# A change to a kernel

A Trainium2 kernel in raw Bass. Each change is traced through the code before it is run; then its result is given, and at the end why.

## The inputs

From the reference program:

~~~python
D_MODEL = 1024
BATCH = 1
SEQ = 256
DEPTH = 2
N_MIXERS = 3
CHUNK = 128
Q_BLOCK = 128
NORM_EPS = 1e-6
MEM_TOKENS = 256
MEM_HEADS = 4
MEM_HEAD_DIM = 128
MEM_WIDTH = MEM_HEADS * MEM_HEAD_DIM
GM_GROUPS = 8
GM_GROUP_DIM = 128
GM_WIDTH = GM_GROUPS * GM_GROUP_DIM
MLA_HEADS = 8
MLA_NOPE = 128
MLA_ROPE = 64
MLA_V = 128
MLA_Q_LORA = 768
MLA_KV_LORA = 256
ROPE_THETA = 10000.0
ML_HEADS = 4
ML_DV = 256
ML_DK = 128
CONV_K = 4
FF_DENSE = 2816
N_EXPERTS = 8
TOP_K = 2
FF_EXPERT = 1792
kernel_name = 'hybrid_gmlp_mla_mlstm_memory_moe_trunk'
~~~

The reference program's inputs, by name, type and shape:

~~~text
x: float32 [1, 256, 1024]
mem: float32 [1, 256, 1024]
positions: int32 [1, 256]
attn_norm: float32 [2, 1024]
mem_norm: float32 [2, 1024]
w_mem_kv: float32 [2, 1024, 1024]
ffn_norm: float32 [2, 1024]
final_norm: float32 [1024]
gm_w_in: float32 [1, 1024, 2560]
gm_v_norm: float32 [1, 1024]
gm_w_s: float32 [1, 8, 128, 128]
gm_b_s: float32 [1, 8, 128]
gm_w_out: float32 [1, 1536, 1024]
mla_w_in: float32 [1, 1024, 1600]
mla_q_norm: float32 [1, 768]
mla_w_uq: float32 [1, 768, 1536]
mla_kv_norm: float32 [1, 256]
mla_w_ukv: float32 [1, 256, 2048]
mla_w_out: float32 [1, 1536, 1024]
ml_w_in: float32 [0, 1024, 3592]
ml_conv_w: float32 [0, 4, 1024]
ml_conv_b: float32 [0, 1024]
ml_gate_b: float32 [0, 8]
ml_h_norm: float32 [0, 1024]
ml_w_out: float32 [0, 1536, 1024]
ff_w_gate: float32 [1, 1024, 2816]
ff_w_up: float32 [1, 1024, 2816]
ff_w_down: float32 [1, 2816, 1024]
moe_w_router: float32 [1, 1024, 8]
moe_b_router: float32 [1, 8]
moe_w_gate: float32 [1, 8, 1024, 1792]
moe_w_up: float32 [1, 8, 1024, 1792]
moe_w_down: float32 [1, 8, 1792, 1024]
~~~

## The kernel

This version passes the check below. Parts that the changes do not touch are left out, as marked.

~~~python
import numpy as np
import concourse.bass as bass
from concourse import mybir
from contextlib import ExitStack
F32 = mybir.dt.float32
F32R = mybir.dt.float32r
I32 = mybir.dt.int32
ALU = mybir.AluOpType
ACT = mybir.ActivationFunctionType
AX = mybir.AxisListType
P = 128
D = 1024
SEQ = 256
NT = SEQ // P
KD = D // P
MH = 4
MEMW = MH * P
GM = 1024
NG = GM // P
HEADS = 8
NOPE, ROPE = 128, 64
QK = NOPE + ROPE
QL, KVL = 768, 256
FF = 2816
FHALF = FF // 2
FB = FHALF // P
FCH = FHALF // 4
E = 8
FE = 1792
EB = FE // P
ECH = FE // 2
EN = ECH // 2
EPS = 1e-6
MEM_SCALE = float(P) ** -0.5
MLA_SCALE = float(QK) ** -0.5
NEG = -1e30
# ... lines 37 to 42 stand in the diff
def two_pi_parts():
    parts, rest = [], TWO_PI
# ... lines 45 to 50 left out
def build(nc, x, mem, positions, attn_norm, mem_norm, w_mem_kv, ffn_norm, final_norm,
# ... lines 52 to 58 left out
    def add(w, k0, k, c0, n):
        units.append((rows(w, k0, k, c0, n), k, n))
        return len(units) - 1
    def add_wide(w, c0):
        return [add(w, 0, 4, c0, 512), add(w, 4, 4, c0, 512)]
# ... lines 64 to 69 left out
    U_Q0 = [add(w, 0, KD, 2 * GM + c, 256) for c in (0, 256)]
    U_K0, U_V0 = add_kv(0)
    U_GV = [add_wide(w, GM + c) for c in (0, 512)]
    U_GU = [add_wide(w, c) for c in (0, 512)]
    U_O0 = add_out(gm_w_out[0])
    U_FF = []
    for h in range(2):
        gu = [(add(ff_w_gate[0], 0, KD, h * FHALF + c * FCH, FCH),
               add(ff_w_up[0], 0, KD, h * FHALF + c * FCH, FCH)) for c in range(4)]
# ... lines 79 to 87 stand in the diff
    U_OUT = (U_O0, U_O1)
    U_MOE = len(units)
# ... lines 90 to 93 left out
    def numbered(*jobs):
        first, n = {}, 0
        for name, count in jobs:
# ... lines 97 to 113 stand in the diff
    A_MOE = A_OF["experts"]
    T_OF = numbered(("x0", 4), ("mem0", 4), ("ws", 2), ("att0", 8), ("u", 4), ("fn0", 4),
                    ("fh0", 6), ("fh1", 6), ("mem1", 4), ("x1", 4), ("c", 4), ("att1", 7), ("rope", 3),
                    ("att1 last", 1), ("lat", 12), ("fn1", 4), ("experts", 0))
    T_X = [T_OF["x0"], T_OF["x1"]]
    T_MEM = [T_OF["mem0"], T_OF["mem1"]]
    T_WS, T_U = T_OF["ws"], T_OF["u"]
    T_FN = [T_OF["fn0"], T_OF["fn1"]]
    T_FH = [T_OF["fh0"], T_OF["fh1"]]
    T_C, T_ROPE = T_OF["c"], T_OF["rope"]
    T_MOE = T_OF["experts"]
    S_MEM = [0, 4]
    S_LAT = 8
    S_MOE = 14
    XN_OF = numbered(("x0", 4), ("mem0", 2), ("fn0", 4), ("mem1", 2), ("x1", 4), ("fn1", 4), ("final", NT))
    N_MEM, N_X, N_FN, N_CQ, N_CKV, N_FINAL = (0, 3), (1, 4), (2, 7), 5, 6, 8
    MEM_GROUPS = [(t, (2 * i, 2 * i + 1), SEQ) for t in range(NT) for i in range(2)]
# ... lines 131 to 139 left out
        def t_out(self, g):
            return self.t0 + 2 * g + 2 if g < self.n - 1 else self.last_out
    ctx = ExitStack()
    with ctx:
        def sb(name, shape, dt=F32):
            return ctx.enter_context(nc.sbuf_tensor(name, shape, dt))
        def sem(name):
            return ctx.enter_context(nc.semaphore(name))
# ... lines 148 to 161 left out
        kr = sb("kr", [P, 2, NT, P])
        kraw = sb("kraw", [P, NT, ROPE])
# ... lines 164 to 173 left out
        ssum = sb("ssum", [P, 9, 2])
        rstd = sb("rstd", [P, 9, 2])
# ... lines 176 to 183 left out
        wr = sb("wr", [P, KD, E])
# ... lines 185 to 192 left out
        A = [[ctx.enter_context(nc.psum_tensor(f"A{p}{t}", [P, 512], F32)) for t in range(2)]
             for p in range(2)]
        T = [ctx.enter_context(nc.psum_tensor(f"T{b}", [P, 512], F32)) for b in range(2)]
        S = [ctx.enter_context(nc.psum_tensor(f"S{b}", [P, 512], F32)) for b in range(2)]
        raw_full = [sem(f"raw_full{i}") for i in range(RAW)]
        hi_done = sem("hi_done")
        lo_done = sem("lo_done")
        used = sem("used")
        t_done, s_done = sem("t_done"), sem("s_done")
        mixed_done, route_mm, scat_done = sem("mixed_done"), sem("route_mm"), sem("scat_done")
# ... lines 203 to 209 stand in the diff
        consts = sem("consts")
        ssum_done = sem("ssum_done")
        rstd_done = sem("rstd_done")
        pool_step = sem("pool_step")
        xn_done = sem("xn_done")
        vss_done, vrs_done, vn_done = sem("vss_done"), sem("vrs_done"), sem("vn_done")
        max_done = sem("max_done")
        exp_done = sem("exp_done")
        prob_done = sem("prob_done")
        rope_ang, rope_cs, rope_done = sem("rope_ang"), sem("rope_cs"), sem("rope_done")
        kr_copied = sem("kr_copied")
        c_ready = sem("c_ready")
        rt_exp_in, rt_exp = sem("rt_exp_in"), sem("rt_exp")
        mask_done, route_done, moe_const = sem("mask_done"), sem("route_done"), sem("moe_const")
        sel_done = sem("sel_done")
# ... lines 225 to 230 left out
        xTv = [a[:, :].rearrange("p (k s) -> p k s", s=SEQ) for a in xT]
        wkv = [a[:, 0:FB * SEQ].rearrange("p (k s) -> p k s", s=SEQ) for a in wk]
# ... lines 233 to 236 left out
        xn = R1[:, :].rearrange("p (t d) -> p t d", t=NT)
        gu = xn
        lat = xn
        memt = R2[:, :].rearrange("p (t d) -> p t d", t=NT)
        gv = memt
        qn = R2[:, :].rearrange("p (h s) -> p h s", h=HEADS)
        xnT = R2[:, :].rearrange("p (k s) -> p k s", k=KD)
# ... lines 244 to 246 left out
        mq = R3[:, 2048:3072].rearrange("p (h s) -> p h s", h=MH)
# ... lines 248 to 260 left out
        junk, junk_v, junk_end = R3[:, 3072:4096], R3[:, 2048:3072], R1[:, 0:D]
        mem_heads = [Heads(MEM_GROUPS, S_MEM[i], T_OF[f"att{i}"], last, KD, mv)
                     for i, last in enumerate((T_OF["att0"] + 7, T_OF["att1 last"]))]
        lat_heads = Heads(LAT_GROUPS, S_LAT, T_OF["lat"], T_OF["lat"] + 11, 0, lv)
        def piece(ring, slots, u, i):
            k, n = shape_of(u)
            at, half = (u % slots) * UNIT, k * n // 2
# ... lines 268 to 272 left out
        def _(sp):
            def load(u, src):
                k, n = shape_of(u)
                at = (u % RAW) * UNIT
                if u >= RAW:
                    sp.wait_ge(lo_done, 2 * (u - RAW) + 2)
# ... lines 279 to 285 stand in the diff
            for u in range(1, U_MOE):
                load(u, units[u][0])
            def expert_loads(e, ve):
                for j in range(MU):
                    u = U_MOE + j
                    k, n = moe_shape[j]
                    if j < 8:
                        w = (moe_w_gate, moe_w_up)[j // 2 % 2]
                        k0, c0 = 4 * (j % 2), ECH * (j // 4)
                    else:
                        w, k0, c0 = moe_w_down, 7 * ((j - 8) // 2), 512 * (j % 2)
                    src = w[0, bass.ds(e, 1), k0 * P:(k0 + k) * P, c0:c0 + n]
                    at = (u % RAW) * UNIT
                    sp.wait_ge(lo_done, ve * (2 * MU) + 2 * (u - RAW) + 2)
# ... lines 300 to 314 left out
        def _(pe):
            def a_job(j):
                if j >= 2:
                    pe.wait_ge(a_free[j % 2], 2 * (j // 2))
                return A[j % 2]
# ... lines 320 to 338 left out
            def project(u, pair, acts, k0=0, first=True, final=True, before=None):
                k, n = shape_of(u)
                for kk in range(k):
                    if before and kk in before:
                        before[kk]()
                    split_ready(u, kk)
                    for t in range(NT):
                        last = three(pair[t][:, 0:n], [a[:, k0 + kk, t * P:(t + 1) * P] for a in acts],
                                     (part(hi, u, kk, 0, n), part(lo, u, kk, 0, n)),
                                     first and kk == 0, final and kk == k - 1)
                last.then_inc(used, 1)
            def project_T(u, out, acts, c0, first=True, late=()):
                k = shape_of(u)[0]
                for kk in range(k):
                    if kk == 4:
                        transposed(*late)
                    if first:
                        split_ready(u, kk)
# ... lines 357 to 365 stand in the diff
            def transposes(j, blocks):
# ... lines 367 to 370 left out
            def transposed(*jobs):
                for j in jobs:
                    pe.wait_ge(t_free[j % 2], 2 * (j // 2 + 1))
            def half_T(src, name, j0, half, parts=2):
                for t in range(NT):
                    pe.wait_ge(xn_done, XN_OF[name] + (2 * half + t + 1 if parts == 2 else t + 1))
                    transposes(j0 + 2 * half + t, [src[:, t, (4 * half + i) * P:(4 * half + i + 1) * P]
                                                   for i in range(4)])
            def attend(a, g, scores):
                if g + 1 < a.n:
                    t, hs, n = a.groups[g + 1]
                    bank = s_job(a.s0 + g + 1)
                    for i, hd in enumerate(hs):
                        last = scores(bank[:, i * n:(i + 1) * n], hd, t, n)
                    last.then_inc(s_done, 1)
                if 0 <= g < a.n:
                    pe.wait_ge(prob_done, a.s0 + g + 1)
                    transposes(a.t_prob(g), [PP[:, g % 2, i * P:(i + 1) * P] for i in range(4)])
                if g >= 1:
                    t, hs, n = a.groups[g - 1]
                    transposed(a.t_prob(g - 1))
                    bank = t_job(a.t_out(g - 1))
                    nk = n // P
                    for i, hd in enumerate(hs):
                        for b in range(nk):
                            at = (i * nk + b) * P
                            last = nc.tensor.matmul(bank[:, i * P:(i + 1) * P],
                                                    a.values[:, b, hd * P:(hd + 1) * P],
                                                    PPT[:, (g - 1) % 2, at:at + P],
                                                    start=b == 0, stop=b == nk - 1)
                    last.then_inc(t_done, 1)
# ... lines 402 to 404 left out
            def lat_scores(out, hd, t, n):
                nc.tensor.matmul(out, qn[:, hd, t * P:(t + 1) * P], kn[:, hd, 0:n],
                                 start=True, stop=False)
                return nc.tensor.matmul(out, qrT[:, hd // 2, t * P:(t + 1) * P],
# ... lines 409 to 415 stand in the diff
                    stages[i]()
# ... lines 417 to 423 stand in the diff
            half_T(xn, "x0", T_X[0], 0)
            half_T(xn, "x0", T_X[0], 1)
# ... lines 426 to 430 left out
            pe.wait_ge(ws_in, 16)
# ... lines 432 to 436 left out
            pair = a_job(A_V[0])
            for n, u in enumerate(U_V0):
                project(u, pair, wkv, 4 * n, n == 0, n == 1)
            att = mem_heads[0]
            for i in range(2):
                pair = a_job(A_GV + i)
# ... lines 443 to 451 left out
            pair = a_job(A_GU)
            project(U_GU[0][0], pair, xTv, 0, True, False)
# ... lines 454 to 479 stand in the diff
            transposed(T_FN[0], T_FN[0] + 1)
            for hf in range(2):
                gu_units, down_units = U_FF[hf]
                j0, tj = A_FF[hf], T_FH[hf]
                def hidden_T(i, b0, nb, chunks, t0=0):
                    j = j0 + 2 * chunks - 1
                    pe.wait_ge(a_free[j % 2], 2 * (j // 2 + 1))
                    for t in range(NT):
                        transposes(tj + 2 * i + t, [fhid[:, t, (b0 + b) * P:(b0 + b + 1) * P]
                                                    for b in range(nb)])
                for c in range(4):
                    project(gu_units[c][0], a_job(j0 + 2 * c), xTv,
                            before={4: second_half_T} if hf == 0 and c == 0 else None)
# ... lines 493 to 496 left out
                    project(gu_units[c][1], a_job(j0 + 2 * c + 1), xTv)
                for c in range(4):
# ... lines 499 to 510 stand in the diff
            pair = a_job(A_V[1])
            project(U_V1[0], pair, xTv, 0, True, False)
            half_T(xn, "x1", T_X[1], 0)
# ... lines 514 to 534 stand in the diff
            for i in range(4):
                u, pair = U_UQ[i], a_job(A_UQ + i)
# ... lines 537 to 547 left out
                last.then_inc(used, 1)
# ... lines 549 to 553 left out
            def keys_values(i):
# ... lines 555 to 565 left out
                last.then_inc(used, 1)
# ... lines 567 to 574 left out
            for j in (A_UKV, A_UKV + 1):
                emptied(j)
# ... lines 577 to 606 stand in the diff
            mask = rt[:, 0]
            nc.tensor.matmul(pair[0][:, 0:E], tris[:, :], mask[:, 0, :], start=True, stop=True)
# ... lines 609 to 613 left out
            def gather(tj, it):
                for b in range(2):
                    pe.wait_ge(t_free[(tj + b) % 2], it * 8 + 2 * ((tj + b) // 2))
                    bank = T[(tj + b) % 2]
                    for i in range(4):
                        d = 4 * b + i
                        n = 0
                        for src in (xs[1], xs[0]):
                            for t in range(NT):
                                last = nc.tensor.matmul(bank[:, i * P:(i + 1) * P],
                                                        src[:, t, d * P:(d + 1) * P],
                                                        sel[:, t * P:(t + 1) * P], start=n == 0, stop=n == 3)
                                n += 1
                    last.then_inc(t_done, 1)
# ... lines 628 to 683 left out
            with pe.Fori(0, rounds) as ve:
                U = U_MOE
# ... lines 686 to 705 left out
                for j in (t1 + 4, t1 + 5):
# ... lines 707 to 713 stand in the diff
        @block.scalar
        def _(act):
            def act_copy(out, in_):
                return nc.scalar.activation(out, in_, ACT.Copy)
            def split(u, it=0):
                act.wait_ge(raw_full[u % RAW], it * (16 * MU // RAW) + 16 * (u // RAW + 1))
                if u >= SPLIT:
                    act.wait_ge(used, it * MU + u - SPLIT + 1)
                for i in range(2):
                    act_copy(piece(hi, SPLIT, u, i), piece(raw, RAW, u, i)).then_inc(hi_done, 1)
            def square_sums(n, src, n_cols=D, c0=0, scratch=junk):
                for t in range(NT):
                    if n or t:
                        act.wait_ge(ssum_done, 2 * n + t)
                    nc.scalar.activation(scratch[:, 0:n_cols], src[:, t, c0:c0 + n_cols], ACT.Square,
                                         accum_out=ssum[:, n, t:t + 1]).then_inc(ssum_done, 1)
# ... lines 730 to 734 left out
            def half_hi(j0, acts, half):
                for t in range(NT):
                    t_hi(j0 + 2 * half + t, acts[0][:, 4 * half:4 * half + 4, t * P:(t + 1) * P])
            def two_heads(u, j, out):
                act.wait_ge(used, u + 1)
                act_copy(out, A[j % 2][0][:, :].rearrange("p (h s) -> p h s", h=2)
                         ).then_inc(a_free[j % 2], 2)
# ... lines 742 to 768 left out
            def scaled(n, t):
                return rstd[:, n, t:t + 1]
            act.dma_start(wsr, gm_w_s[0].rearrange("g t s -> t g s")).then_inc(ws_in, 16)
# ... lines 772 to 776 left out
            act.dma_start(wr[:, :, :], moe_w_router[0].rearrange("(k p) e -> p k e", p=P)).then_inc(rout_in, 16)
# ... lines 778 to 780 left out
            half_hi(T_X[0], xTv, 1)
# ... lines 782 to 792 stand in the diff
                split(U_K0[i] + 2)
            def memory_values(layer, us):
                split(us[0] + 2)
                j = A_V[layer]
                act.wait_ge(used, us[1] + 1)
                act_copy(mv[:, 0, :], A[j % 2][0][:, :]).then_inc(a_free[j % 2], 1)
            memory_values(0, U_V0)
            split(U_V0[1] + 2)
            att = mem_heads[0]
            act.wait_ge(rstd_done, N_X[0] + 1)
            def gelu(u, j, dst, i):
                act.wait_ge(used, u + 1)
                for t in range(NT):
                    nc.scalar.activation(dst[:, t, i * 512:(i + 1) * 512], A[j % 2][t][:, :], ACT.Gelu,
                                         scale=scaled(N_X[0], t)).then_inc(a_free[j % 2], 1)
# ... lines 808 to 814 left out
            split(U_GU[0][0] + 2)
            attend(att, 4, mem_scale(0))
# ... lines 817 to 823 stand in the diff
                    t_hi(T_U + 2 * b + t, xTv[0][:, 4 * b:4 * b + 4, t * P:(t + 1) * P])
            def residual_in(j0):
# ... lines 826 to 836 stand in the diff
            square_sums(N_FN[0], h)
            half_hi(T_FN[0], xTv, 1)
            split(c1 + 2)
            act.wait_ge(rstd_done, N_FN[0] + 1)
            for hf in range(2):
                gu_units, down_units = U_FF[hf]
                j0, tj = A_FF[hf], T_FH[hf]
# ... lines 844 to 846 left out
                for c in range(4):
                    g, u = gu_units[c]
                    act.wait_ge(used, g + 1)
# ... lines 850 to 853 left out
                    for t in range(NT):
                        nc.scalar.activation(fsilu[:, t, :], A[j % 2][t][:, 0:FCH], ACT.Silu,
                                             scale=scaled(N_FN[0], t)).then_inc(a_free[j % 2], 1)
                    if c >= 2:
                        hidden_hi(c - 2, 4 * (c - 2), 4)
                    split(g + 2)
# ... lines 860 to 865 stand in the diff
                        nc.scalar.activation(cs[:, :, :, :], cs[:, :, :, :], ACT.Sin).then_inc(rope_cs, 1)
# ... lines 867 to 874 stand in the diff
            square_sums(N_X[1], h)
# ... lines 876 to 880 left out
            act.wait_ge(used, U_V1[1] + 1)
            j = A_V[1]
            act_copy(mv[:, 0, :], A[j % 2][0][:, :]).then_inc(a_free[j % 2], 1)
# ... lines 884 to 906 stand in the diff
                act.wait_ge(used, u + 1)
                act_copy(qn[:, 2 * i:2 * i + 2, :], A[j % 2][0][:, :].rearrange("p (h s) -> p h s", h=2)
# ... lines 909 to 911 left out
            def keys_values(i):
                u, j = U_UKV[i], A_UKV + 2 * i
                act.wait_ge(used, u + 1)
# ... lines 915 to 917 left out
                act_copy(lv[:, 0, i * 512:(i + 1) * 512], A[j % 2][0][:, :]).then_inc(a_free[j % 2], 1)
# ... lines 919 to 929 left out
            att = lat_heads
            attend(att, -1, lat_scale)
            keys_values(1)
# ... lines 933 to 940 stand in the diff
            def router_in(half):
# ... lines 942 to 956 left out
            def gathered_hi(tj, it):
                for b in range(2):
                    j = tj + b
                    act.wait_ge(t_done, it * 8 + j + 1)
                    act_copy(xg[0][:, b * 512:(b + 1) * 512], T[j % 2][:, :]).then_inc(t_free[j % 2], 1)
# ... lines 962 to 983 left out
            with act.Fori(0, rounds) as ve:
# ... lines 985 to 1000 left out
                split(U + 9, ve)
# ... lines 1002 to 1016 stand in the diff
            def step(ins):
# ... lines 1018 to 1020 left out
            def split(u, it=0):
                for i in range(2):
                    dve.wait_ge(hi_done, it * (2 * MU) + 2 * u + i + 1)
                    nc.vector.tensor_tensor(piece(lo, SPLIT, u, i), piece(raw, RAW, u, i),
                                            piece(hi, SPLIT, u, i).bitcast(F32), ALU.subtract
                                            ).then_inc(lo_done, 1)
            def normalise(n, src, dst, gain):
                dve.wait_ge(rstd_done, n + 1)
                for t in range(NT):
                    nc.vector.scalar_tensor_tensor(dst[:, t, :], src[:, t, :], rstd[:, n, t:t + 1],
                                                   gain[:, :], ALU.mult, ALU.mult).then_inc(xn_done, 1)
# ... lines 1032 to 1044 left out
            def half_lo(j0, acts, half):
                for t in range(NT):
                    hi_part, lo_part = [a[:, 4 * half:4 * half + 4, t * P:(t + 1) * P] for a in acts]
                    t_lo(j0 + 2 * half + t, lo_part, hi_part)
# ... lines 1049 to 1075 left out
            def mem_stage(layer, g, u):
                maxima(mem_heads[layer], g, lambda t: qscale[:, layer, t:t + 1], False)
                if u:
                    split(u)
                probabilities(mem_heads[layer], g)
# ... lines 1081 to 1083 left out
            def memory_values(layer, us):
                j = A_V[layer]
                dve.wait_ge(used, us[1] + 1)
                nc.vector.tensor_copy(mv[:, 1, :], A[j % 2][1][:, :]).then_inc(a_free[j % 2], 1)
            def add_residual(j, c0, n, u):
                dve.wait_ge(used, u + 1)
                for t in range(NT):
                    nc.vector.tensor_tensor(h[:, t, c0:c0 + n], A[j % 2][t][:, 0:n], h[:, t, c0:c0 + n],
                                            ALU.add).then_inc(a_free[j % 2], 1)
# ... lines 1093 to 1100 stand in the diff
            half_lo(T_X[0], xTv, 1)
            split(1)
            dve.wait_ge(gb1_first, 16)
# ... lines 1104 to 1111 stand in the diff
            for i in range(2):
                j = T_WS + i
# ... lines 1114 to 1130 left out
            for t in range(NT):
# ... lines 1132 to 1134 left out
                if t == 0:
                    step(red)
# ... lines 1137 to 1142 stand in the diff
                v = gv[:, t, :].rearrange("p (g c) -> p g c", g=NG)
# ... lines 1144 to 1157 stand in the diff
                    u_g = gu[:, :, g * P:(g + 1) * P]
                    mixed = A[j % 2][i // 2][:, (i % 2) * SEQ:(i % 2 + 1) * SEQ]
# ... lines 1160 to 1174 stand in the diff
            add_residual(A_OUT[0], 0, 512, c0)
            added(A_OUT[0])
# ... lines 1177 to 1208 left out
            for hf in range(2):
# ... lines 1210 to 1215 left out
                for c in range(4):
# ... lines 1217 to 1220 left out
                    dve.wait_ge(used, u + 1)
                    jg, ju = j0 + 2 * c, j0 + 2 * c + 1
                    dve.wait_ge(a_free[jg % 2], 2 * (jg // 2 + 1))
                    for t in range(NT):
                        nc.vector.scalar_tensor_tensor(fhid[:, t, c * FCH:(c + 1) * FCH],
                                                       A[ju % 2][t][:, 0:FCH], rstd[:, N_FN[0], t:t + 1],
                                                       fsilu[:, t, :], ALU.mult, ALU.mult
                                                       ).then_inc(a_free[ju % 2], 1)
# ... lines 1229 to 1234 stand in the diff
                        dve.wait_ge(mem2_in, 16)
                        normalise(N_MEM[1], memt, memt, GB1)
# ... lines 1237 to 1244 stand in the diff
            times_gain(0, GB2)
            times_gain(1, GB2)
# ... lines 1247 to 1249 left out
            half_lo(T_X[1], wkv, 0)
            memory_values(1, U_V1)
# ... lines 1252 to 1264 stand in the diff
                for n, c0, c1 in ((N_CQ, 0, QL), (N_CKV, QL, D)):
                    last = nc.vector.scalar_tensor_tensor(lat[:, t, c0:c1], lat[:, t, c0:c1],
                                                          rstd[:, n, t:t + 1], GB1[:, c0:c1],
# ... lines 1268 to 1283 stand in the diff
                for i, (a, b) in enumerate(((x1, c), (x2, s_), (x2, c), (x1, s_))):
                    step(nc.vector.tensor_tensor(scratch[i], a, b, ALU.mult))
# ... lines 1286 to 1312 left out
            def keys_values(i):
                u, j = U_UKV[i], A_UKV + 2 * i
                dve.wait_ge(used, u + 1)
# ... lines 1316 to 1326 left out
            keys_values(1)
# ... lines 1328 to 1334 stand in the diff
            dve.wait_ge(gb1_in, 80)
# ... lines 1336 to 1354 left out
            for t in range(NT):
                last = nc.vector.scalar_tensor_tensor(lg[:, t, :], A[j % 2][t][:, 0:E],
# ... lines 1357 to 1400 left out
            def gathered_lo(tj, it):
                for b in range(2):
                    j, cols = tj + b, slice(b * 512, (b + 1) * 512)
                    dve.wait_ge(t_free[j % 2], it * 8 + 2 * (j // 2) + 1)
                    nc.vector.tensor_tensor(xg[1][:, cols], T[j % 2][:, :], xg[0][:, cols].bitcast(F32),
                                            ALU.subtract).then_inc(t_free[j % 2], 1)
# ... lines 1407 to 1440 left out
            with dve.Fori(0, rounds) as ve:
# ... lines 1442 to 1450 left out
                dve.wait_ge(t_done, ve * 8 + t1 + 2)
# ... lines 1452 to 1457 left out
                split(U + 9, ve)
# ... lines 1459 to 1466 stand in the diff
            output_lo(1, rounds)
# ... lines 1468 to 1549 left out
~~~

## The check

Each version is built for the chip and then run in the instruction-level simulator with its race detector on. The run must end, and the outputs must be finite and agree with the reference within bounds. A version can fail by a data race, a semaphore race, a deadlock, NaN or inf, wrong values, a read of memory that it has not written, or a refusal by the build. The simulator fills memory that was never written with NaN and refuses most reads of bytes that still belong to an earlier tile. The race detector takes semaphore waits and drains, with what follows from them, as order. Queue order serves between TensorE's matmuls and transposes, except in the row-tile case below; on another engine it does not order a compute instruction's write after an earlier compute instruction's read, whatever the distance. It also counts as data races, when nothing orders them, two engines on one PSUM bank and 32-partition quadrant, reads included; two matmuls from different row tiles of one tiling mode into one bank and quadrant; and two Pool instructions in which different Q7 cores both read or both write the same 16 partitions, the cores being counted from each operand's start partition. A wait on an engine's compute instruction covers its earlier compute instructions. Most reads of SBUF or PSUM bytes last written under another tensor's name are refused, padding included.

## Change 1, to the kernel above

~~~diff
--- before.py
+++ after.py
@@ -37,6 +37,7 @@
 MAGIC = 12582912.0
 TWO_PI = 2 * np.pi
 CAT = KD + MH
+C_CHUNKS = ((0, 384), (384, 352), (736, 352))
 OUT_ROWS = (KD, 0, 4)
 UNIT = 3584
 RAW, SPLIT = 3, 2
@@ -79,9 +80,8 @@
         U_FF.append((gu, [add(ff_w_down[0], h * FB, FB, c * 256, 256) for c in range(4)]))
     U_K1, U_V1 = add_kv(1)
     w = mla_w_in[0]
-    U_C = [add_wide(w, c) for c in (0, 512)]
+    U_C = [add(w, 0, KD, c0, n) for c0, n in C_CHUNKS]
     U_Q1 = [add(w, 0, KD, QL + KVL + ROPE + c, 256) for c in (0, 256)]
-    U_KR = add(w, 0, KD, QL + KVL, ROPE)
     U_UQ = [add(mla_w_uq[0], 0, QL // P, c * 2 * QK, 2 * QK) for c in range(4)]
     U_UKV = [add(mla_w_ukv[0], 0, KVL // P, c * 1024, 1024) for c in range(2)]
     U_O1 = add_out(mla_w_out[0])
@@ -97,17 +97,17 @@
             first[name] = n
             n += count
         return first
-    A_OF = numbered(("q0", 2), ("k0", 2), ("v0", 1), ("gv", 2), ("gu", 2), ("mix", 2), ("out0", 2),
-                    ("ff0", 12), ("ff1", 12), ("k1", 2), ("v1", 1), ("c", 2), ("q1", 2), ("kr", 1),
+    A_OF = numbered(("q0", 2), ("k0", 2), ("v0", 1), ("gv", 2), ("gu", 4), ("out0", 2),
+                    ("ff0", 12), ("ff1", 12), ("k1", 2), ("v1", 1), ("c", 3), ("q1", 2),
                     ("uq", 4), ("ukv", 4), ("out1", 2), ("router", 2), ("experts", 0))
     A_Q = [A_OF["q0"], A_OF["q1"]]
     A_K = [A_OF["k0"], A_OF["k1"]]
     A_V = [A_OF["v0"], A_OF["v1"]]
     A_GV, A_GU = A_OF["gv"], A_OF["gu"]
-    A_MIX = A_OF["mix"]
+    A_MIX = A_GU + 1
     A_OUT = [A_OF["out0"], A_OF["out1"]]
     A_FF = [A_OF["ff0"], A_OF["ff1"]]
-    A_C, A_KR = A_OF["c"], A_OF["kr"]
+    A_C = A_OF["c"]
     A_UQ = A_OF["uq"]
     A_UKV = A_OF["ukv"]
     A_RT = A_OF["router"]
@@ -203,7 +203,8 @@
         a_free = [sem(f"a_free{i}") for i in range(2)]
         t_free = [sem(f"t_free{i}") for i in range(2)]
         s_free = [sem(f"s_free{i}") for i in range(2)]
-        x_in, mem_in, ws_in = sem("x_in"), sem("mem_in"), sem("ws_in")
+        x_in = [sem(f"x_in{i}") for i in range(2)]
+        mem_in, ws_in = sem("mem_in"), sem("ws_in")
         gb1_first, gb2_first = sem("gb1_first"), sem("gb2_first")
         gb1_in, gb2_in = sem("gb1_in"), sem("gb2_in")
         gbs_in, rope_in, rout_in, mem2_in = sem("gbs_in"), sem("rope_in"), sem("rout_in"), sem("mem2_in")
@@ -279,7 +280,10 @@
                 sp.dma_start(raw[:, at:at + k * n].rearrange("p (k n) -> p k n", n=n),
                              src).then_inc(raw_full[u % RAW], 16)
             sp.dma_start(GB2[:, :], attn_norm[0].partition_broadcast(P)).then_inc(gb2_first, 16)
-            sp.dma_start(h[:, :, :], x[0].rearrange("(t p) d -> p t d", p=P)).then_inc(x_in, 16)
+            for half in range(2):
+                cols = slice(half * 512, (half + 1) * 512)
+                sp.dma_start(h[:, :, cols], x[0][:, cols].rearrange("(t p) d -> p t d", p=P)
+                             ).then_inc(x_in[half], 16)
             load(0, units[0][0])
             sp.dma_start(memt, mem[0].rearrange("(t p) d -> p t d", p=P)).then_inc(mem_in, 16)
             sp.dma_start(GB1[:, :], mem_norm[0].partition_broadcast(P)).then_inc(gb1_first, 16)
@@ -357,9 +361,11 @@
                     last = three(out, (part(hi, u, kk, c0, P), part(lo, u, kk, c0, P)),
                                  [a[:, kk, :] for a in acts], kk == 0, kk == k - 1)
                 return last
-            def heads_T(u, j, acts, late=()):
+            def heads_T(u, j, acts, late=(), between=None):
                 bank = a_job(j)[0]
                 for i in range(2):
+                    if i and between:
+                        between()
                     last = project_T(u, bank[:, i * SEQ:(i + 1) * SEQ], acts, i * P, i == 0,
                                      () if i else late)
                 last.then_inc(used, 1)
@@ -409,7 +415,7 @@
                                         krT[:, hd % 2, 0:n], start=False, stop=True)
             def emptied(j):
                 pe.wait_ge(a_free[j % 2], 2 * (j // 2 + 1))
-            def out_projection(layer, stages, before_last):
+            def out_projection(layer, stages, inside):
                 pair = [None, None]
                 for i in range(6):
                     r, c = i // 2, i % 2
@@ -417,7 +423,7 @@
                     if r == 0:
                         pair[c] = a_job(A_OUT[layer] + c)
                     project(U_OUT[layer][r][c], pair[c], xTv, OUT_ROWS[r], r == 0, r == 2,
-                            before_last if i == 5 else None)
+                            inside.get(i))
             def nothing():
                 pass
             pe.wait_ge(consts, 1)
@@ -454,26 +460,29 @@
             attend(att, 3, mem_scores)
             project(U_GU[0][1], pair, xTv, 4, False, True)
             attend(att, 4, mem_scores)
-            pair = a_job(A_GU + 1)
-            for n, u in enumerate(U_GU[1]):
-                project(u, pair, xTv, 4 * n, n == 0, n == 1)
-            pe.wait_ge(vn_done, NT)
-            for j in range(2):
-                pair = a_job(A_MIX + j)
+            def mix(j):
+                pair = a_job(A_MIX + 2 * j)
                 for i in range(4):
                     g = 4 * j + i
                     last = nc.tensor.matmul(pair[i // 2][:, (i % 2) * SEQ:(i % 2 + 1) * SEQ], wsT[:, g, :],
                                             gv[:, :, g * P:(g + 1) * P], start=True, stop=True)
                 last.then_inc(mixed_done, 1)
+            pair = a_job(A_GU + 2)
+            project(U_GU[1][0], pair, xTv, 0, True, False)
+            pe.wait_ge(vn_done, NT)
+            mix(0)
+            project(U_GU[1][1], pair, xTv, 4, False, True)
+            mix(1)
             def gated_T(b):
-                emptied(A_MIX + b)
+                emptied(A_MIX + 2 * b)
                 for t in range(NT):
                     transposes(T_U + 2 * b + t, [gu[:, t, (4 * b + i) * P:(4 * b + i + 1) * P]
                                                  for i in range(4)])
-            out_projection(0, (lambda: transposed(att.t_out(2), att.t_out(3)), lambda: gated_T(0),
-                               lambda: transposed(T_U, T_U + 1), lambda: gated_T(1),
+            gated_T(0)
+            out_projection(0, (lambda: transposed(att.t_out(2), att.t_out(3)), lambda: gated_T(1),
+                               lambda: transposed(T_U, T_U + 1), nothing,
                                lambda: transposed(T_U + 2, T_U + 3), nothing),
-                           {3: lambda: half_T(xn, "fn0", T_FN[0], 0)})
+                           {5: {3: lambda: half_T(xn, "fn0", T_FN[0], 0)}})
             def second_half_T():
                 half_T(xn, "fn0", T_FN[0], 1)
                 transposed(T_FN[0] + 2, T_FN[0] + 3)
@@ -499,12 +508,14 @@
                     u, pair = down_units[c], a_job(j0 + 8 + c)
                     if c == 0:
                         transposed(tj, tj + 1, tj + 2, tj + 3)
-                    def last_hidden_T():
-                        hidden_T(2, 8, 3, 4)
-                        transposed(tj + 4, tj + 5)
-                    project(u, pair, wkv, before={8: last_hidden_T} if c == 0 else None)
-                    if hf == 1 and c >= 2:
-                        half_T(memt, "mem1", T_MEM[1], c - 2, 1)
+                    before = {}
+                    if c == 0:
+                        before = {5: lambda: hidden_T(2, 8, 3, 4), 8: lambda: transposed(tj + 4, tj + 5)}
+                    if hf == 1 and c == 3:
+                        before = {4: lambda: half_T(memt, "mem1", T_MEM[1], 1, 1)}
+                    project(u, pair, wkv, before=before)
+                    if hf == 1 and c == 2:
+                        half_T(memt, "mem1", T_MEM[1], 0, 1)
             transposed(T_MEM[1], T_MEM[1] + 1)
             for i in range(2):
                 heads_T(U_K1[i], A_K[1] + i, xTv, (T_MEM[1] + 2, T_MEM[1] + 3))
@@ -514,21 +525,16 @@
             project(U_V1[1], pair, xTv, 4, False, True)
             half_T(xn, "x1", T_X[1], 1)
             transposed(T_X[1], T_X[1] + 1)
-            for i in range(2):
-                pair = a_job(A_C + i)
-                for n, u in enumerate(U_C[i]):
-                    if n == 1 and i == 0:
-                        transposed(T_X[1] + 2, T_X[1] + 3)
-                    project(u, pair, wkv, 4 * n, n == 0, n == 1)
-            for i in range(2):
-                heads_T(U_Q1[i], A_Q[1] + i, wkv)
-            pe.wait_ge(c_ready, NT)
+            for i in range(3):
+                project(U_C[i], a_job(A_C + i), wkv,
+                        before=None if i else {4: lambda: transposed(T_X[1] + 2, T_X[1] + 3)})
             def latents_T(half):
+                pe.wait_ge(c_ready, NT)
                 for t in range(NT):
                     transposes(T_C + 2 * half + t, [lat[:, t, (4 * half + i) * P:(4 * half + i + 1) * P]
                                                     for i in range(4)])
-            latents_T(0)
-            project(U_KR, a_job(A_KR), wkv)
+            heads_T(U_Q1[0], A_Q[1], wkv)
+            heads_T(U_Q1[1], A_Q[1] + 1, wkv, between=lambda: latents_T(0))
             latents_T(1)
             transposed(T_C, T_C + 1)
             att = mem_heads[1]
@@ -577,30 +583,34 @@
             att = lat_heads
             attend(att, -1, lat_scores)
             keys_values(1)
-            for j in (A_UKV + 2, A_UKV + 3):
-                emptied(j)
+            def stage_2():
+                for j in (A_UKV + 2, A_UKV + 3):
+                    emptied(j)
+                attend(att, 2, lat_scores)
+            def rows_8():
+                attend(att, 0, lat_scores)
+                transposed(mem_heads[1].t_out(2), mem_heads[1].t_out(3))
             def rows_0():
-                attend(att, 2, lat_scores)
                 attend(att, 3, lat_scores)
                 transposed(att.t_out(0), att.t_out(1), att.t_out(2))
             def rows_4():
-                attend(att, 5, lat_scores)
                 attend(att, 6, lat_scores)
                 transposed(att.t_out(3), att.t_out(4), att.t_out(5))
-            def rows_8():
-                attend(att, 0, lat_scores)
-                transposed(mem_heads[1].t_out(2), mem_heads[1].t_out(3))
-            out_projection(1, (rows_8, lambda: attend(att, 1, lat_scores), rows_0,
-                               lambda: attend(att, 4, lat_scores), rows_4, nothing),
-                           {3: lambda: half_T(xn, "fn1", T_FN[1], 0)})
-            half_T(xn, "fn1", T_FN[1], 1)
-            transposed(*range(T_FN[1], T_FN[1] + 4))
+            out_projection(1, (rows_8, nothing, rows_0, nothing, rows_4, nothing),
+                           {0: {3: lambda: attend(att, 1, lat_scores)}, 1: {2: stage_2},
+                            2: {3: lambda: attend(att, 4, lat_scores)},
+                            3: {2: lambda: attend(att, 5, lat_scores)},
+                            5: {3: lambda: half_T(xn, "fn1", T_FN[1], 0)}})
             pair = a_job(A_RT)
             pe.wait_ge(rout_in, 32)
-            for t in range(NT):
-                for kk in range(KD):
-                    last = nc.tensor.matmul(pair[t][:, 0:E], xnT[:, kk, t * P:(t + 1) * P], wr[:, kk, :],
-                                            start=kk == 0, stop=kk == KD - 1)
+            for half in range(2):
+                if half:
+                    half_T(xn, "fn1", T_FN[1], 1)
+                transposed(T_FN[1] + 2 * half, T_FN[1] + 2 * half + 1)
+                for t in range(NT):
+                    for kk in range(4 * half, 4 * half + 4):
+                        last = nc.tensor.matmul(pair[t][:, 0:E], xnT[:, kk, t * P:(t + 1) * P],
+                                                wr[:, kk, :], start=kk == 0, stop=kk == KD - 1)
             last.then_inc(route_mm, 1)
             pair = a_job(A_RT + 1)
             pe.wait_ge(mask_done, 1)
@@ -707,7 +717,8 @@
                     pe.wait_ge(t_free[j % 2], ve * 8 + 2 * (j // 2 + 1))
                 down(ve, U + 10, 0, 1)
                 pe.wait_ge(sel_done, ve + 2)
-                gather(t1 + 6, ve)
+                with pe.If(ve < rounds - 1):
+                    gather(t1 + 6, ve)
                 down(ve, U + 11, 1, 1)
             scatter(0, rounds)
             scatter(1, rounds)
@@ -782,11 +793,14 @@
             act.wait_ge(mem_in, 16)
             square_sums(N_MEM[0], memt)
             split(1)
+            for half in range(2):
+                act.wait_ge(x_in[half], 16)
             square_sums(N_X[0], h)
-            for i in range(2):
-                two_heads(U_Q0[i], A_Q[0] + i, mq[:, 2 * i:2 * i + 2, :])
-                split(U_Q0[i] + 2)
+            two_heads(U_Q0[0], A_Q[0], mq[:, 0:2, :])
+            split(U_Q0[0] + 2)
+            two_heads(U_Q0[1], A_Q[0] + 1, mq[:, 2:4, :])
             half_hi(T_MEM[0], wkv, 0)
+            split(U_Q0[1] + 2)
             half_hi(T_MEM[0], wkv, 1)
             for i in range(2):
                 two_heads(U_K0[i], A_K[0] + i, mk[:, 2 * i:2 * i + 2, :])
@@ -817,7 +831,7 @@
             gelu(U_GU[0][1], A_GU, gu, 0)
             split(U_GU[0][1] + 2)
             split(U_GU[1][0] + 2)
-            gelu(U_GU[1][1], A_GU + 1, gu, 1)
+            gelu(U_GU[1][1], A_GU + 2, gu, 1)
             split(U_GU[1][1] + 2)
             def gated_hi(b):
                 for t in range(NT):
@@ -826,11 +840,10 @@
                 for j in (j0, j0 + 1):
                     act.wait_ge(a_free[j % 2], 2 * (j // 2 + 1))
             (a0, a1), (b0, b1), (c0, c1) = U_OUT[0]
+            gated_hi(0)
             split(a0 + 2)
-            gated_hi(0)
-            split(a1 + 2)
             gated_hi(1)
-            for u in (b0, b1, c0):
+            for u in (a1, b0, b1, c0):
                 split(u + 2)
             half_hi(T_FN[0], xTv, 0)
             residual_in(A_OUT[0])
@@ -860,6 +873,8 @@
                     split(u + 2)
                 hidden_hi(2, 8, 3)
                 for c in range(4):
+                    if hf == 1 and c == 3:
+                        half_hi(T_MEM[1], xTv, 1)
                     split(down_units[c] + 2)
                     if hf == 0 and c == 3:
                         act.wait_ge(rope_ang, 1)
@@ -867,8 +882,8 @@
                     if hf == 1 and c == 0:
                         act.wait_ge(mem2_in, 16)
                         square_sums(N_MEM[1], memt)
-                    if hf == 1 and c >= 2:
-                        half_hi(T_MEM[1], xTv, c - 2)
+                    if hf == 1 and c == 2:
+                        half_hi(T_MEM[1], xTv, 0)
             residual_in(A_FF[1] + 10)
             for j in (A_FF[1] + 8, A_FF[1] + 9):
                 act.wait_ge(a_free[j % 2], 2 * (j // 2 + 1))
@@ -884,23 +899,26 @@
             half_hi(T_X[1], wkv, 1)
             split(U_V1[1] + 2)
             act.wait_ge(rstd_done, N_X[1] + 1)
-            for i in range(2):
-                split(U_C[i][0] + 2)
-                act.wait_ge(used, U_C[i][1] + 1)
+            for i, (c0, n) in enumerate(C_CHUNKS):
                 j = A_C + i
-                nc.scalar.activation(lat[:, 0, i * 512:(i + 1) * 512], A[j % 2][0][:, :], ACT.Copy,
+                act.wait_ge(used, U_C[i] + 1)
+                if c0 + n > D:
+                    nc.scalar.activation(kraw[:, 0, :], A[j % 2][0][:, D - c0:n], ACT.Copy,
+                                         scale=scaled(N_X[1], 0))
+                    n = D - c0
+                nc.scalar.activation(lat[:, 0, c0:c0 + n], A[j % 2][0][:, 0:n], ACT.Copy,
                                      scale=scaled(N_X[1], 0)).then_inc(a_free[j % 2], 1)
-                split(U_C[i][1] + 2)
-            for j in (A_C, A_C + 1):
+                split(U_C[i] + 2)
+            for j in range(A_C, A_C + 3):
                 act.wait_ge(a_free[j % 2], 2 * (j // 2 + 1))
             square_sums(N_CQ, lat, QL)
             square_sums(N_CKV, lat, KVL, QL)
-            for i in range(2):
-                two_heads(U_Q1[i], A_Q[1] + i, mq[:, 2 * i:2 * i + 2, :])
-                split(U_Q1[i] + 2)
+            two_heads(U_Q1[0], A_Q[1], mq[:, 0:2, :])
+            split(U_Q1[0] + 2)
             half_hi(T_C, xTv, 0)
-            split(U_KR + 2)
+            two_heads(U_Q1[1], A_Q[1] + 1, mq[:, 2:4, :])
             half_hi(T_C, xTv, 1)
+            split(U_Q1[1] + 2)
             att = mem_heads[1]
             for i in range(4):
                 u, j = U_UQ[i], A_UQ + i
@@ -933,8 +951,7 @@
             split(U_UKV[1] + 2)
             attend(att, 0, lat_scale)
             (a0, a1), (b0, b1), (c0, c1) = U_OUT[1]
-            for u, stages in ((a0, (1,)), (a1, (2, 3)), (b0, (4,)), (b1, (5, 6)), (c0, ())):
-                act.wait_ge(used, u + 1)
+            for stages, u in (((1,), a0), ((2, 3), a1), ((4,), b0), ((5, 6), b1), ((), c0)):
                 for g in stages:
                     attend(att, g, lat_scale)
                 split(u + 2)
@@ -1002,15 +1019,20 @@
                 hidden_hi(1, t1 + 4, ve)
                 split(U + 10, ve)
                 split(U + 11, ve)
-                gathered_hi(t1 + 6, ve)
                 with act.If(ve < rounds - 1):
+                    gathered_hi(t1 + 6, ve)
                     split(U, ve + 1)
                     split(U + 1, ve + 1)
             output_hi(0, rounds)
             output_hi(1, rounds)
-            for c in range(2):
-                act.wait_ge(s_free[(S_MOE + 4 + c) % 2], rounds * 3 + (S_MOE + 4 + c) // 2 + 1)
-            square_sums(N_FINAL, h, scratch=junk_end)
+            for t in range(NT):
+                for c in range(2):
+                    s = S_MOE + 2 + 2 * t + c
+                    act.wait_ge(s_free[s % 2], rounds * 3 + s // 2 + 1)
+                if t:
+                    act.wait_ge(ssum_done, 2 * N_FINAL + 1)
+                nc.scalar.activation(junk_end, h[:, t, :], ACT.Square,
+                                     accum_out=ssum[:, N_FINAL, t:t + 1]).then_inc(ssum_done, 1)
         @block.vector
         def _(dve):
             steps = [0]
@@ -1093,8 +1115,9 @@
             def added(j):
                 dve.wait_ge(a_free[j % 2], 2 * (j // 2 + 1))
             dve.wait_ge(gb2_first, 16)
-            dve.wait_ge(x_in, 16)
+            dve.wait_ge(x_in[0], 16)
             times_gain(0, GB2)
+            dve.wait_ge(x_in[1], 16)
             times_gain(1, GB2)
             half_lo(T_X[0], xTv, 0)
             split(0)
@@ -1104,8 +1127,8 @@
             dve.wait_ge(mem_in, 16)
             normalise(N_MEM[0], memt, memt, GB1)
             split(U_Q0[0] + 2)
+            half_lo(T_MEM[0], wkv, 0)
             split(U_Q0[1] + 2)
-            half_lo(T_MEM[0], wkv, 0)
             half_lo(T_MEM[0], wkv, 1)
             dve.wait_ge(consts, 1)
             dve.wait_ge(ssum_done, 2 * N_X[0] + 2)
@@ -1137,6 +1160,7 @@
                 else:
                     red.then_inc(vss_done, 1)
             mem_stage(0, 3, U_GU[0][0] + 2)
+            mem_stage(0, 4, U_GU[0][1] + 2)
             dve.wait_ge(vrs_done, 1)
             dve.wait_ge(gb1_in, 16)
             for t in range(NT):
@@ -1144,14 +1168,11 @@
                 step(nc.vector.tensor_tensor(v, v, vrs[:, t, :].unsqueeze(2).to_broadcast([P, NG, P]),
                                              ALU.mult))
                 nc.vector.tensor_tensor(gv[:, t, :], gv[:, t, :], GB1[:, :], ALU.mult).then_inc(vn_done, 1)
-            mem_stage(0, 4, U_GU[0][1] + 2)
             split(U_GU[1][0] + 2)
-            split(U_GU[1][1] + 2)
             dve.wait_ge(gbs_in, 16)
-            for j in (A_GU, A_GU + 1):
-                dve.wait_ge(a_free[j % 2], 2 * (j // 2 + 1))
-            for jj in range(2):
-                j = A_MIX + jj
+            def gate(jj):
+                added(A_GU + 2 * jj)
+                j = A_MIX + 2 * jj
                 dve.wait_ge(mixed_done, jj + 1)
                 for i in range(4):
                     g = 4 * jj + i
@@ -1160,15 +1181,18 @@
                     last = nc.vector.scalar_tensor_tensor(u_g, mixed.rearrange("p (t c) -> p t c", t=NT),
                                                           gbs[:, g:g + 1], u_g, ALU.add, ALU.mult)
                 last.then_inc(a_free[j % 2], 2)
+            gate(0)
+            split(U_GU[1][1] + 2)
             def gated_lo(b):
                 for t in range(NT):
                     hi_part, lo_part = [a[:, 4 * b:4 * b + 4, t * P:(t + 1) * P] for a in xTv]
                     t_lo(T_U + 2 * b + t, lo_part, hi_part)
             (a0, a1), (b0, b1), (c0, c1) = U_OUT[0]
+            gated_lo(0)
+            gate(1)
             split(a0 + 2)
-            gated_lo(0)
+            gated_lo(1)
             split(a1 + 2)
-            gated_lo(1)
             split(b0 + 2)
             split(b1 + 2)
             dve.wait_ge(gb2_in, 16)
@@ -1229,6 +1253,8 @@
                     split(u + 2)
                 hidden_lo(2, 8, 3)
                 for c in range(4):
+                    if hf == 1 and c == 3:
+                        half_lo(T_MEM[1], xTv, 1)
                     add_residual(j0 + 8 + c, c * 256, 256, down_units[c])
                     if hf == 1 and c == 1:
                         dve.wait_ge(gb1_in, 32)
@@ -1237,8 +1263,8 @@
                     split(down_units[c] + 2)
                     if hf == 0 and c == 1:
                         rotary_angles()
-                    if hf == 1 and c >= 2:
-                        half_lo(T_MEM[1], xTv, c - 2)
+                    if hf == 1 and c == 2:
+                        half_lo(T_MEM[1], xTv, 0)
             dve.wait_ge(gb2_in, 32)
             for c in range(4):
                 added(A_FF[1] + 8 + c)
@@ -1252,13 +1278,16 @@
             half_lo(T_X[1], wkv, 1)
             split(U_V1[1] + 2)
             memory_scale(1)
-            for i in range(2):
-                split(U_C[i][0] + 2)
-                dve.wait_ge(used, U_C[i][1] + 1)
+            for i, (c0, n) in enumerate(C_CHUNKS):
                 j = A_C + i
-                nc.vector.tensor_scalar(lat[:, 1, i * 512:(i + 1) * 512], A[j % 2][1][:, :],
-                                        rstd[:, N_X[1], 1:2], None, ALU.mult).then_inc(a_free[j % 2], 1)
-                split(U_C[i][1] + 2)
+                dve.wait_ge(used, U_C[i] + 1)
+                if c0 + n > D:
+                    nc.vector.tensor_scalar(kraw[:, 1, :], A[j % 2][1][:, D - c0:n], rstd[:, N_X[1], 1:2],
+                                            None, ALU.mult)
+                    n = D - c0
+                nc.vector.tensor_scalar(lat[:, 1, c0:c0 + n], A[j % 2][1][:, 0:n], rstd[:, N_X[1], 1:2], None,
+                                        ALU.mult).then_inc(a_free[j % 2], 1)
+                split(U_C[i] + 2)
             dve.wait_ge(rstd_done, N_CKV + 1)
             dve.wait_ge(gb1_in, 64)
             for t in range(NT):
@@ -1268,16 +1297,10 @@
                                                           ALU.mult, ALU.mult)
                 last.then_inc(c_ready, 1)
             split(U_Q1[0] + 2)
+            half_lo(T_C, xTv, 0)
+            half_lo(T_C, xTv, 1)
             split(U_Q1[1] + 2)
-            half_lo(T_C, xTv, 0)
-            dve.wait_ge(used, U_KR + 1)
-            for t in range(NT):
-                nc.vector.tensor_scalar(kraw[:, t, :], A[A_KR % 2][t][:, 0:ROPE],
-                                        rstd[:, N_X[1], t:t + 1], None, ALU.mult
-                                        ).then_inc(a_free[A_KR % 2], 1)
-            split(U_KR + 2)
-            half_lo(T_C, xTv, 1)
-            added(A_KR)
+            added(A_C + 2)
             def rotate(src, dst, scratch, heads):
                 c, s_ = [cs[:, i].unsqueeze(2).to_broadcast([P, NT, heads, 32]) for i in range(2)]
                 x1, x2 = src[:, :, :, 0:32], src[:, :, :, 32:64]
@@ -1328,7 +1351,7 @@
             split(U_UKV[1] + 2)
             lat_stage(0)
             (a0, a1), (b0, b1), (c0, c1) = U_OUT[1]
-            for u, stages in ((a0, (1,)), (a1, (2, 3)), (b0, (4,)), (b1, (5, 6))):
+            for stages, u in (((1,), a0), ((2, 3), a1), ((4,), b0), ((5, 6), b1)):
                 for g in stages:
                     lat_stage(g)
                 split(u + 2)
@@ -1459,8 +1482,8 @@
                 hidden_lo(1, t1 + 4, ve)
                 split(U + 10, ve)
                 split(U + 11, ve)
-                gathered_lo(t1 + 6, ve)
                 with dve.If(ve < rounds - 1):
+                    gathered_lo(t1 + 6, ve)
                     split(U, ve + 1)
                     split(U + 1, ve + 1)
             output_lo(0, rounds)
~~~

### Trace

1. The diff, hunk by hunk.
- `C_CHUNKS` and `U_C`: three units of widths 384, 352, 352 replace four `U_C` units and `U_KR`.
- `A_OF`: mix jobs interleave with `gu`; `c` has three jobs; `kr` goes.
- `x_in`: two semaphores, one DMA per 512 columns of `h`.
- PE: `mix`, `gated_T`, `hidden_T`, `mem1` transposes, `latents_T` and latent `attend` stages move; the router runs in halves; the last `gather` is skipped.
- ACT and DVE: matching reorders, new `kraw` writes, one `used` wait removed, `gathered_hi/lo` under `If`.
- Final square sums: one wait pair per token tile.

2. Numbering. The jobs are gv 5-6, gu 7-10, out0 11-12, v1 39, c 40-42, q1 43-44, uq 45, ukv 49-52, out1 53-54, router 55. From out0 to v1 and from uq on, the numbers are unchanged. The widest new unit is 8×384 = 3072 ≤ `UNIT` 3584. `U_MOE` falls by 2. The slot is `u % RAW`, and the `raw_full` count grows by 16×12/3 per round for any offset, since MU = 12 (four down units after `j < 8`). The split chain runs V1[0]→C0, V1[1]→C1, C0→C2, C1→Q1[0], C2→Q1[1], Q1[0]→UQ0, Q1[1]→UQ1 on both engines, so no unit is skipped.

3. `x_in`. Each DMA has its own semaphore, as the Trainium skill, "DMA: Bandwidth & Descriptors", asks for transfers in flight together. DVE waits for `x_in[0]` before `times_gain(0)` and for `x_in[1]` before `times_gain(1)`. ACT waits for both before `square_sums(N_X[0], h)`. The body of `times_gain` is left out.

4. Mix jobs. Can the interleave share a bank or lock?
- Job 9 (pair 1) waits for `a_free[1] >= 8`, reached by the gelu of job 7.
- `mix(0)` is job 8 (pair 0) and waits for `a_free[0] >= 8`, reached by job 6.
- `gate(0)` waits for `added(7)` and `mixed_done` 1, and raises `a_free[0]` to 10, which `mix(1)` (job 10) and `gated_T(0)` need.
- `gate(1)` waits for `added(9)`, `a_free[1] >= 10`, before reading `gu` columns 512:1024. It gives 12, which `emptied(10)` and job 12 need.

The open group of job 9 is in pair 1, so `start=True` in pair 0 clears none of its bits. `vn_done` now follows `mem_stage(0, 4, ...)`, whose split needs `used` of `U_GU[0][1]`, issued on PE before the `vn_done` wait. `gated_hi(0)` overwrites `xTv` blocks 0-3 after transposes issued behind the `U_GU[1]` matmuls. No cycle forms.

5. Feed-forward moves. `hidden_T(2, 8, 3, 4)` runs at kk = 5, and blocks 8-10 are first read after `transposed(tj + 4, tj + 5)` at kk = 8. The second `mem1` half is transposed at kk = 4 of down unit 3, whose split was made at c = 1. ACT and DVE both empty half 0 at the end of c = 2 and half 1 at the start of c = 3, before anything that needs `used` of unit 3. The T order agrees on all three engines.

6. Latent chunks. For i = 2, 736 + 352 = 1088 > 1024, so columns 288:352 (64 = `ROPE`) go to `kraw` and 0:288 go to `lat[736:1024]`. ACT reads `A[0][0]` and DVE reads `A[0][1]`, separate banks. Neither `kraw` write carries an increment. Each is followed on its engine by the `lat` write with `then_inc(a_free[0], 1)`, and a wait on that covers the earlier instruction. `added(A_C + 2)` waits for 44 before `rotate`. Job 44's increment of 2 needs `a_job(44)`, itself waiting for 44, so only job 42's pair meets that value.

7. Second queries. `latents_T(0)` sits between the two heads of job 44 and waits for `c_ready`. That needs ACT's two `square_sums`, which precede `two_heads(U_Q1[0])` and depend only on jobs 40-42. The removed `U_KR` block took its `a_job(A_KR)` with it; is `mq` still ordered? `transposed(T_C, T_C + 1)` follows `half_hi(T_C, xTv, 0)`, issued after `two_heads(U_Q1[0])`. Job 44's copy precedes `half_hi(T_C, xTv, 1)` and is also covered by `a_job(46)`. The place of the first score on heads 2-3 is in lines left out.

8. Layer 1 output projection. `emptied(51)` and `emptied(52)` now come only before `attend(att, 2)`. `LAT_GROUPS` is left out. `rows_0` waits for `t_out(0..2)` to project rows 0-3, which points to groups 0-2 covering heads 0-3. `attend(1)` then scores group 2 from the first keys, and group 3 is first scored in `stage_2`, behind both waits. Progress by hand:
- PE reaches `attend(1)` at kk = 3 of a0. ACT's `used >= a0 + 1` wait, the line removed, would have held its `attend(1)` until a0 had finished.
- `attend(2)` inside a1 follows `split(a0 + 2)`, which needs only a0.
- `attend(4)` inside b0 follows `split(a1 + 2)`, and `attend(5)` inside b1 follows `split(b0 + 2)`.

Each split depends on a finished unit. Outputs for heads 0-3 land while blocks 8-11 are read, and outputs for heads 4-7 while blocks 0-3 are read.

9. Router. `pair[0]` and `pair[1]` are separate banks, `start` is set at kk = 0 only, and the transposes between the halves go to `T`. By the Trainium skill, "PSUM — Partial Sum Buffer", a first matmul clears bits only in its own bank, so both sums survive. Half h waits for T jobs 2h and 2h + 1, which hold blocks 4h to 4h + 3 for both tiles.

10. Skipped gather. PE, ACT and DVE skip jobs t1 + 6 and t1 + 7 under the same condition, `ve < rounds - 1`. Earlier rounds keep 8 jobs each, so every printed `it * 8` wait is reachable. After the loop `t_done` is 2 lower than before. `scatter`, `output_hi` and `output_lo` are left out, and no printed wait uses `rounds * 8`.

11. Final sums. With `S_MOE` = 14, t = 0 waits for `rounds * 3 + 9` on both banks (jobs 16, 17) and t = 1 for `rounds * 3 + 10` (jobs 18, 19), the old values. Whether jobs 16 and 17 are both tile 0, and whether later scatters read `R1[:, 0:D]`, lies in lines left out. The dropped wait `ssum_done >= 16` guarded squares into `junk`, a different buffer from `junk_end`. The second write to `junk_end` waits for 17, and the count still ends at 18.

12. Weighing. No printed line gives an unordered access, an unreachable count or an illegal operand. The open points are the job order in `scatter` (step 11) and any T count after the loop (step 10), both unprinted. The riskiest new printed access is DVE's read of `kraw[:, 0, :]`, written by ACT without its own increment, and `added(A_C + 2)` closes it. The version is expected to pass.

Verdict before the run: it passes the check (chance of passing: 66 in 100).

### Result

The version passed the check.

## Why change 1 passed

A near version failed with a data race:

~~~text
PsumBankConflict: PSUM bank conflict (core 0): Activation READ(A00) and the earlier DVE READ(A00) both use PSUM bank 0, partitions 0-31, and nothing orders them: the earlier instruction is DVE instruction #258 and engine Activation is only synchronized with DVE instructions through #254.
Prior Instruction I-5815 : DVE TensorScalarPtr wait:S[used]>=51 out=[dt.float32@kraw_set:[[128, 128], [1, 64]]] in=[dt.float32@A00_set+288:[[512, 128], [1, 64]], dt.float32@rstd_set+8:[[18, 128], [1, 1]]] op0=AluOpType.mult reverse0=False op1=AluOpType.bypass reverse1=False apply_transpose=False is_tensor_scalar_addr=False is_scalar_tensor_tensor=False is_tensor_tensor_scan=False negate_second_output=False 
[cut]
~~~

From that version to this one:

~~~diff
--- before.py
+++ after.py
@@ -903,5 +903,8 @@
                 j = A_C + i
                 act.wait_ge(used, U_C[i] + 1)
-                n = min(n, D - c0)
+                if c0 + n > D:
+                    nc.scalar.activation(kraw[:, 0, :], A[j % 2][0][:, D - c0:n], ACT.Copy,
+                                         scale=scaled(N_X[1], 0))
+                    n = D - c0
                 nc.scalar.activation(lat[:, 0, c0:c0 + n], A[j % 2][0][:, 0:n], ACT.Copy,
                                      scale=scaled(N_X[1], 0)).then_inc(a_free[j % 2], 1)
@@ -1280,7 +1283,6 @@
                 dve.wait_ge(used, U_C[i] + 1)
                 if c0 + n > D:
-                    for t in range(NT):
-                        last = nc.vector.tensor_scalar(kraw[:, t, :], A[j % 2][t][:, D - c0:n],
-                                                       rstd[:, N_X[1], t:t + 1], None, ALU.mult)
+                    nc.vector.tensor_scalar(kraw[:, 1, :], A[j % 2][1][:, D - c0:n], rstd[:, N_X[1], 1:2],
+                                            None, ALU.mult)
                     n = D - c0
                 nc.vector.tensor_scalar(lat[:, 1, c0:c0 + n], A[j % 2][1][:, 0:n], rstd[:, N_X[1], 1:2], None,
~~~

The tightest place is the third latent chunk, job 42 (pair 0). Folding the rope key into it gives each bank two reads: columns 0:288 to `lat` and 288:352 to `kraw`. Before the change `kraw` had a job of its own, which only DVE read.

In the near version DVE still looped `for t in range(NT)` over `A[j % 2][t][:, D - c0:n]`, so it read `A[0][0]`, which ACT also reads. I-5815 is that instruction: `A00_set+288` with 64 columns, `rstd_set+8` (4×2 + 0, tile 0), and `used>=51` (`U_C[2] + 1`). The ACT partner is cut from the message. It is likely the copy into `lat[:, 0, c0:c0 + n]`. Both engines wait on the same `used` value and not on each other.

The rule is in the message, and the Trainium skill, "PSUM — Partial Sum Buffer", states it too: two engines on one bank and quadrant collide, even when both only read and the columns are disjoint.

This version moves tile 0 to ACT (`nc.scalar.activation(kraw[:, 0, :], A[j % 2][0][:, D - c0:n], ...)`), and DVE keeps `A[j % 2][1]`. Each bank then has one reader. The following `lat` writes raise `a_free[0]` to 44, and `added(A_C + 2)` waits for that value before `rotate`. This version was not run on a chip.

The trace in hindsight. Step 6 decided it: "ACT reads `A[0][0]` and DVE reads `A[0][1]`, separate banks" is exactly the property the near version lacked, and its count of 44 for `added(A_C + 2)` holds.

Several steps rested on left-out lines or inference:
- Step 2: MU = 12.
- Step 3: the body of `times_gain`.
- Step 7: the first score on heads 2-3.
- Step 8: the layout of `LAT_GROUPS`.
- Step 10: T counts after the loop.
- Step 11: the job order in `scatter` and the scratch of the preceding squares.

The pass settles these doubts for the simulator run with these inputs: no wait after the skipped `gather` hung, and the per-tile final sums raised no race.

To carry over. When two projections are merged into one PSUM job whose banks are divided between ScalarE and VectorE, check that every added read, even of other columns, runs on the engine that already reads that bank or is ordered by a semaphore. If the added write carries no increment, find the later compute instruction on the same engine whose increment its reader waits for.
